# A change to a kernel

A Trainium2 kernel in raw Bass. Each change is traced through the code before it is run; then its result is given, and at the end why.

## The inputs

From the reference program:

~~~python
D_MODEL = 1024
BATCH = 1
SEQ = 512
DEPTH = 2
DEC_BATCH = 8
DEC_SEQ = 16
PAST_LEN = 256
CHUNK = 64
WINDOW = 128
WINDOW_CHUNKS = WINDOW // CHUNK
H_A = 8
KV_A = 2
G_A = H_A // KV_A
HD_A = 64
H_B = 8
Q_LORA = 384
KV_LORA = 256
NOPE_B = 64
ROPE_B = 32
HALF_B = ROPE_B // 2
V_B = 64
ROPE_THETA = 10000.0
N_BUCKETS = 32
MAX_DISTANCE = 128
D_FF = int(math.ceil(8 * D_MODEL / 3 / 256)) * 256
EPS = 1e-6
QBLOCK = 128
NEG = -1e30
SPLITS = [H_A * HD_A, KV_A * HD_A, KV_A * HD_A, Q_LORA, KV_LORA, ROPE_B, D_MODEL, D_MODEL]
D_IN = sum(SPLITS)
SPLIT_IDX = [int(i) for i in np.cumsum(SPLITS)[:-1]]
kernel_name = 'hybrid_swa_sink_mla_streaming_step'
_drawn_inputs = setup_inputs
def setup_inputs(seed: int = 0) -> dict:
    key = jax.random.key(seed)
    ks = jax.random.split(key, 24)
    def nrm(i, shape, scale):
        return jax.random.normal(ks[i], shape, jnp.float32) * scale
    wrows = min(WINDOW, PAST_LEN)
    return {
        'x_prompt': nrm(0, (BATCH, SEQ, D_MODEL), 1.0),
        'x_sample': nrm(1, (DEC_BATCH, DEC_SEQ, D_MODEL), 1.0),
        'cache_a_k': nrm(2, (DEPTH, DEC_BATCH, wrows, KV_A, HD_A), 1.0),
        'cache_a_v': nrm(3, (DEPTH, DEC_BATCH, wrows, KV_A, HD_A), 1.0),
        'cache_b_ckv': nrm(4, (DEPTH, DEC_BATCH, PAST_LEN, KV_LORA), 1.0),
        'cache_b_kpe': nrm(5, (DEPTH, DEC_BATCH, PAST_LEN, ROPE_B), 1.0),
        'rel_table': nrm(6, (N_BUCKETS, H_A), 0.5),
        'g_mix': 1.0 + nrm(7, (DEPTH, D_MODEL), 0.01),
        'w_in': nrm(8, (DEPTH, D_MODEL, D_IN), D_MODEL ** -0.5),
        'sink_a': nrm(9, (DEPTH, H_A), 0.5),
        'g_cq': 1.0 + nrm(10, (DEPTH, Q_LORA), 0.01),
        'w_uq': nrm(11, (DEPTH, Q_LORA, H_B * (NOPE_B + ROPE_B)), Q_LORA ** -0.5),
        'g_ckv': 1.0 + nrm(12, (DEPTH, KV_LORA), 0.01),
        'w_ukv': nrm(13, (DEPTH, KV_LORA, H_B * (NOPE_B + V_B)), KV_LORA ** -0.5),
        'w_oa': nrm(14, (DEPTH, H_A * HD_A, D_MODEL), (H_A * HD_A) ** -0.5),
        'w_ob': nrm(15, (DEPTH, H_B * V_B, D_MODEL), (H_B * V_B) ** -0.5),
        'w_out': nrm(16, (DEPTH, D_MODEL, D_MODEL), D_MODEL ** -0.5),
        'g_ffn': 1.0 + nrm(17, (DEPTH, D_MODEL), 0.01),
        'w_gate': nrm(18, (DEPTH, D_MODEL, D_FF), D_MODEL ** -0.5),
        'w_up': nrm(19, (DEPTH, D_MODEL, D_FF), D_MODEL ** -0.5),
        'w_down': nrm(20, (DEPTH, D_FF, D_MODEL), D_FF ** -0.5),
        'g_final': 1.0 + nrm(21, (D_MODEL,), 0.01),
    }
def setup_inputs(seed=0):
    import zlib
    import numpy as np
    out = dict(_drawn_inputs(seed))
    spreads = {}
    factors = {'g_mix': 5.52,
     'sink_a': 64.0,
     'g_cq': 8.0,
     'g_ckv': 5.74,
     'g_ffn': 5.419,
     'g_final': 30.078}
    for name, (base, spread) in spreads.items():
        noise = np.random.default_rng([zlib.crc32(name.encode()), seed]).standard_normal(out[name].shape)
        drawn = base * np.exp(spread * noise) if base else spread * noise
        out[name] = __import__('jax').numpy.asarray(drawn.astype(out[name].dtype))
    for name, factor in factors.items():
        out[name] = (out[name] * factor).astype(out[name].dtype)
    return out
~~~

## The kernel

This version passes the check below. Parts that the changes do not touch are left out, as marked.

~~~python
import math
from contextlib import ExitStack
import numpy as np
import concourse.bass as bass
from concourse import mybir
F32 = mybir.dt.float32
F32R = mybir.dt.float32r
ALU = mybir.AluOpType
ACT = mybir.ActivationFunctionType
AX = mybir.AxisListType
P = 128
D_MODEL, DEPTH = 1024, 2
# ... lines 13 to 15 left out
H_B, NOPE, ROPE, V_B = 8, 64, 32, 64
# ... lines 17 to 21 left out
T = SEQ + DEC_BATCH * DEC_SEQ
HALF = T // 2
KD = D_MODEL // P
# ... lines 25 to 27 left out
QK_B = NOPE + ROPE
SCALE_A, SCALE_B = HD_A**-0.5, QK_B**-0.5
SEEN = PAST - (PAST // CHUNK - 1) * CHUNK
# ... lines 31 to 37 stand in the diff
A11, S2, A12, S3, S1, A22, S4 = range(7)
N_IN = 12
GATES = 2 * KD
# ... lines 41 to 46 left out
UNIT_OUT = UNIT_MERGE + KD
UNIT_FF = UNIT_OUT + KD
UNIT_DOWN = UNIT_FF + 2 * FF_LEAD
UNITS = UNIT_DOWN + KD * len(FF_PASSES)
# ... lines 51 to 55 left out
TILE_MERGE = TILE_UV + N_QT
TILE_OUT = TILE_MERGE + 2 * KD
TILE_FF = TILE_OUT + KD
TILE_DOWN = TILE_FF + 2 * FF_LEAD
TILES = TILE_DOWN + KD * len(FF_PASSES)
AHEAD_RAW, AHEAD_HI = 4, 2
LEAD = 3
# ... lines 63 to 90 left out
def gate_unit(g, block=0):
    if g < GATES_A:
        return N_IN + g
# ... lines 94 to 99 stand in the diff
def act_block(i):
    p = next(p for p in range(len(FF_PASSES)) if i in pass_pairs(p))
    return i - pass_pairs(p)[0] + (FF_LEAD if p == 0 else 0)
# ... lines 103 to 110 left out
    at, n = {}, 0
# ... lines 112 to 127 left out
    at, n = {}, 0
# ... lines 129 to 152 left out
    def __init__(self, sem, per_layer, first=0):
        self.sem, self.per_layer, self.first, self.n, self.base = sem, per_layer, first, 0, None
    def layer(self, l):
        self.base, self.n = l * self.per_layer + self.first, 0
    def fire(self, ins):
        ins.then_inc(self.sem, 1)
        self.n += 1
        return (self.base if self.base is not None else 0) + self.n
# ... lines 161 to 163 left out
        self.kept, self.each, self.at = self.base, each, self.n
# ... lines 165 to 170 left out
def build(nc, io):
    with ExitStack() as ctx:
        base = (nc.sbuf_base + 31) // 32 * 32
        arena = [base]
        def at(name, shape, dt, offset):
            return nc.alloc_sbuf_tensor_at(name, shape, dt, offset=offset)
# ... lines 177 to 181 left out
        def sem(name):
            return ctx.enter_context(nc.semaphore(name))
        xT = keep("xT", [P, KD, T])
        h_off = arena[0]
        h_hi, h_lo = keep("h_hi", [P, KD, T], F32R), keep("h_lo", [P, KD, T], F32R)
        w_raw = keep("w_raw", [P, 2, KD * P])
        w_hi, w_lo = keep("w_hi", [P, 2, KD * P], F32R), keep("w_lo", [P, 2, KD * P], F32R)
        ident, ones = keep("ident", [P, P]), keep("ones", [P, P])
        rope_cos, rope_sin, rope_sign = keep("rope_cos", [P, T]), keep("rope_sin", [P, T]), keep("rope_sign", [P, 1])
        rstd = keep("rstd", [P, T])
        rstd_off = arena[0]
        rstd_q, rstd_c = keep("rstd_q", [P, T]), keep("rstd_c", [P, T])
        sum_off = arena[0]
        sum_x, sum_c = keep("sum_x", [P, T]), keep("sum_c", [P, T])
# ... lines 196 to 198 left out
        g_norm = keep("g_norm", [P, 2 * DEPTH + 1, KD])
        g_cq, g_ckv = keep("g_cq", [P, DEPTH, KQ]), keep("g_ckv", [P, DEPTH, KC])
        sink_p, sink_s = keep("sink_p", [P, DEPTH, 4]), keep("sink_s", [P, DEPTH, 1])
        eps, warm = keep("eps", [P, 1]), keep("warm", [P, 1])
        nm, sd = keep("nm", [P, 2, 4]), keep("sd", [P, 2, 4])
        den, se, rd = keep("den", [P, 2, 4]), keep("se", [P, 2, 4]), keep("rd", [P, 2, 4])
        rstd5 = keep("rstd5", [P, T // P])
        A0 = arena[0]
# ... lines 207 to 251 left out
        o_hi = at("o_hi", [P, 8, T], F32R, A0 + 2 * KD * T * 4)
        o_lo = at("o_lo", [P, 8, T], F32R, A0 + 3 * KD * T * 4)
        assert A0 + 4 * KD * T * 4 <= H0
# ... lines 255 to 262 stand in the diff
        N0 += KH * HALF * 4
        b2_hi, b2_lo, t12_hi, t12_lo, t34_hi, t34_lo = (
            at(name, [P, KH, T], F32R, N0 + n * KH * T * 4)
# ... lines 266 to 288 left out
        def part_source(i, o):
            if o in part_raw:
                return part_raw[o][:, :]
            unit, half = raw_part[o]
# ... lines 293 to 296 left out
        acc = ctx.enter_context(nc.psum_tensor("acc", [P, 2, 2, 512], F32))
        psS = ctx.enter_context(nc.psum_tensor("psS", [P, 2, 512], F32))
        psU = ctx.enter_context(nc.psum_tensor("psU", [P, 2, 512], F32))
# ... lines 300 to 312 left out
        s_w_hi, s_w_lo, w_started = sem("w_hi_made"), sem("w_lo_made"), sem("unit_started")
        acc_full, s_evac = sem("acc_full"), sem("evacuated")
        s_h, s_xsum, s_csum = sem("h_ready"), sem("xsum_ready"), sem("csum_ready")
        s_sq, s_warm = sem("squared"), sem("table_loaded_early")
        stat_done, s_sqrt = sem("stat_done"), sem("sqrt_done")
# ... lines 318 to 333 left out
        s_sig, s_mix, s_silu, s_act = sem("gate_tanh_done"), sem("mix_ready"), sem("silu_done"), sem("act_ready")
# ... lines 335 to 338 left out
        s_hhi, s_cq_scaled = sem("h_hi_ready"), sem("cq_scaled")
        s_part, s_last, s_final_add, s_final_sq = sem("part_full"), sem("last_x"), sem("final_added"), sem("final_squared")
# ... lines 341 to 346 stand in the diff
        pair_loaded = [[sem(f"pair_loaded{r}{n}") for n in range(2)] for r in range(2)]
        s_product = sem("product_done")
# ... lines 349 to 361 left out
        def two(ap):
            return ap.rearrange("p (a b) -> p a b", a=2)
        def free3(ap):
            return ap.rearrange("p (a b) -> p a b", b=P)
        def wait_alone(engine, sem_, value):
            engine.wait_ge(sem_, value)
            engine.sem_inc(waits_counted, 1)
# ... lines 369 to 520 left out
        def _(pool):
            pool.memset(eps[:, :], EPS).then_inc(consts_made, 1)
            def lows(first, count):
                with pool.Fori(0, count // 2) as i:
                    for s in range(2):
                        pool.wait_ge(s_w_hi, i * 2 + (first + s + 1))
                        pool.wait_ge(w_started, i * 2 + (first + s))
                        pool.tensor_tensor(w_lo[:, s, :], w_raw[:, s, :], w_hi[:, s, :], ALU.subtract).then_inc(s_w_lo, 1)
            def low(n):
                pool.wait_ge(s_w_hi, n + 1)
# ... lines 531 to 551 stand in the diff
                for u in range(2):
                    pool.wait_ge(pair_loaded[raw_of(i)][u], 16 * RAW_USE[now])
                for n, (o, x, y, op) in enumerate(((S1, a21, a22, ALU.add), (S2, part_raw[S1][:, :], a11, ALU.subtract),
# ... lines 555 to 557 left out
                    if now or n:
                        pool.wait_ge(s_sum, 4 * now + (n if n in (0, 1) else n - 1))
                    pool.tensor_tensor(part_raw[o][:, :], x, y, op).then_inc(s_sum, 1)
# ... lines 561 to 569 stand in the diff
            pool.wait_ge(s_xg, KD)
            pool.wait_ge(spread_copied, 1)
            for n, k in enumerate(POOL_Y):
                pool.tensor_tensor(xT[:, k, :], xT[:, k, :], rstd[:, :], ALU.mult).then_inc(s_y_pool, 1)
        @block.scalar
        def _(act):
            sqr, sqt = Signal(s_sq, 5 + 2 * KD, KD), Signal(s_sqrt, 4)
            def high(l, k, i=None, each=0, cols=KD * P):
                slot, pair = k % 2, k // 2
                loaded = l * (16 * UNITS // 2) + 16 * (pair + 1)
                used = l * UNITS + k
                if i is not None:
                    loaded, used = loaded + i * (8 * each), used + i * each
                act.wait_ge(w_loaded[slot], loaded)
                act.wait_ge(w_started, used)
                act.activation(w_hi[:, slot, 0:cols], w_raw[:, slot, 0:cols], ACT.Copy).then_inc(s_w_hi, 1)
            made = [0]
            def part_high(l, i, o):
                now = l * PAIRS + i
                made[0] += 1
                assert made[0] == OPERAND[now, o]
                if o in part_raw:
                    act.wait_ge(s_sum, 4 * now + 1 + (S1, S2, S3, S4).index(o))
                else:
                    unit = raw_part[o][0]
                    act.wait_ge(pair_loaded[raw_of(i)][unit], 16 * RAW_USE[now])
                if i > 0:
                    act.wait_ge(s_product, PRODUCT[now - 1, o])
                elif o == A11:
                    act.wait_ge(acc_full, l * TILES + TILE_FF)
# ... lines 600 to 605 stand in the diff
                    act.wait_ge(s_last_two, now - 1)
                act.wait_ge(s_product, PRODUCT[now, A11])
                act.activation(half_p1[(i + 1) % 2][:, 0:HALF], bank_a[bank_set(i)], ACT.Copy).then_inc(s_p1, 1)
            def silu_first(l, i):
                now = l * PAIRS + i
                act.wait_ge(s_act, l * (D_FF // P) + (FF_LEAD + i))
                act.wait_ge(s_product, PRODUCT[now, A12])
# ... lines 613 to 616 left out
            def act_high(l, i):
                act.wait_ge(s_times, l * PAIRS + i + 1)
# ... lines 619 to 632 stand in the diff
            def lead_high(l, t):
# ... lines 634 to 649 stand in the diff
                part_high(l, 0, A12)
                part_high(l, 0, S3)
# ... lines 652 to 656 left out
            def pass_cycles(l, p):
                pairs, n = pass_pairs(p), FF_PASSES[p]
                for i in pairs:
# ... lines 660 to 671 left out
                    if i < pairs[-1]:
                        part_high(l, i + 1, S2)
                        part_high(l, i + 1, A12)
                        part_high(l, i + 1, S3)
                high(l, UNIT_DOWN + KD * p, cols=n * P)
# ... lines 677 to 686 stand in the diff
                act.activation(warm[:, :], eps[:, :], ACT.Sqrt).then_inc(s_warm, 1)
                act.wait_ge(stat_done, l * 4 + (k + 1))
                sqt.fire(act.activation(two(dst[:, :]), src[:, :, 0:HALF], ACT.Sqrt, bias=eps[:, 0:1], scale=1.0 / n))
            for k in range(KD // 2):
                act.dma_start(xT[:, k, :], io["xT"][:, k, :]).then_inc(x_loaded[k], 16)
            def first_hi(n):
                act.wait_ge(w_loaded[n], 16)
                act.activation(w_hi[:, n, :], w_raw[:, n, :], ACT.Copy).then_inc(s_w_hi, 1)
            def first_square(k):
                act.activation(sq_all[:, k, :], xT[:, k, :], ACT.Square).then_inc(s_sq, 1)
# ... lines 697 to 787 left out
            for l in range(DEPTH):
# ... lines 789 to 829 left out
                for t, (u, block_) in enumerate(UQ_AT):
                    if block_ == 0:
                        high(l, UNIT_UQ + u + 1)
                    if t >= 2:
                        act.wait_ge(acc_full, l * TILES + (TILE_UQ + t + 1))
                        act.activation(two(qB[0:NOPE, 2 * (t - 2) + 1, :]), acc2(t)[NOPE:P], ACT.Copy,
                                       scale=SCALE_B).then_inc(s_nope, 1)
# ... lines 837 to 862 left out
                for k in range(8):
                    act.activation(o_hi[:, k, :], o_all[:, k, :], ACT.Copy).then_inc(s_ohi, 1)
# ... lines 865 to 871 left out
                for c in range(KD):
                    high(l, UNIT_OUT + c + AHEAD_HI)
# ... lines 874 to 881 stand in the diff
                    pass_cycles(l, p)
                    if p < len(FF_PASSES) - 1:
# ... lines 884 to 891 stand in the diff
                        act.activation(warm[:, :], eps[:, :], ACT.Sqrt).then_inc(s_warm, 1)
                        for c in range(KD):
                            if c < KD - 2:
                                high(l, unit + c + 2, cols=n_k * P)
                            for n, (t0, t1) in enumerate([(0, T)] if c < KD - 1 else [(0, CUT), (CUT, T)]):
                                if c < KD - 1:
                                    act.wait_ge(s_evac, l * TILES + (CREDIT + tile + c + 1))
# ... lines 899 to 904 left out
                            if c < KD - 1:
                                act.activation(xT[:, c, :], xT[:, c, :], ACT.Copy,
                                               scale=g_norm[:, 2 * DEPTH, c:c + 1]).then_inc(s_xg, 1)
                    else:
                        for c in range(KD):
                            if c < KD - 1:
                                high(l, unit + c + 2, cols=(n if c < KD - 2 else KD) * P)
# ... lines 912 to 917 stand in the diff
                    sqr.done()
                    sqt.done()
            act.wait_ge(s_tokens, 1)
            act.activation(rstd5[:, :], psU[:, 1, 0:T // P], ACT.Sqrt, bias=eps[:, 0:1], scale=1.0 / D_MODEL).then_inc(s_tok_root, 1)
            act.activation(xT[:, KD - 1, :], xT[:, KD - 1, :], ACT.Copy, scale=g_norm[:, 2 * DEPTH, KD - 1:KD]).then_inc(s_xg, 1)
            act.wait_ge(s_spread_again, 1)
            act.activation(two(rstd[:, :]), acc2(0), ACT.Copy).then_inc(spread_copied, 1)
            for n, k in enumerate(POOL_Y):
                act.wait_ge(s_y_pool, n + 1)
                act.dma_start(io["yT"][:, k, :], xT[:, k, :]).then_inc(y_out, 16)
        @block.tensor
        def _(pe):
            def unit_ready(n):
                pe.wait_ge(s_w_lo, n + 1)
            def tile_free(m):
                pe.wait_ge(s_evac, m + 1)
            def reduce_sum(src, dst):
                for half in range(2):
                    last = pe.matmul(dst[:, half, 0:HALF], ones[:, :], src[:, half * HALF:(half + 1) * HALF],
                                     start=True, stop=True)
                last.then_inc(stat_done, 1)
# ... lines 939 to 941 left out
            def score_a(l, j):
# ... lines 943 to 957 left out
                else:
                    b = j - J_SA
                    t0 = SEQ + b * DEC_SEQ
                    for g in range(KV_A):
# ... lines 962 to 964 left out
                        last = pe.matmul(psS[r, s, SEEN:KEYS_A], q, kT[r, t0:t0 + DEC_SEQ], start=True, stop=True,
                                         skip_group_check=True)
# ... lines 967 to 1054 left out
            def gate_blocks(l, g, blocks):
# ... lines 1056 to 1058 left out
                for k in blocks:
# ... lines 1060 to 1063 left out
                    whi, wlo = w_hi[:, slot, k * P:(k + 1) * P], w_lo[:, slot, k * P:(k + 1) * P]
# ... lines 1065 to 1109 left out
            def pair(l, i, unit, tile_, hi, lo, n_k, last_wait=None):
                for s in range(2):
                    u, m = l * UNITS + (unit + s), l * TILES + (tile_ + s)
                    if i is not None:
                        u, m = u + i * 2, m + i * 2
# ... lines 1115 to 1128 stand in the diff
                            for half in range(2):
                                last = pe.matmul(acc[:, s, half, 0:HALF], w[:, s, k * P:(k + 1) * P],
                                                 x[:, k, half * HALF:(half + 1) * HALF], start=s0, stop=s1)
                                if s0 and half == 0:
                                    last.then_inc(w_started, 1)
                    last.then_inc(acc_full, 1)
            def lead_block(l, s, k, h_seen):
                if k == 0:
                    unit_ready(l * UNITS + s)
                    tile_free(l * TILES + s)
                if s == 0:
                    pe.wait_ge(s_h, h_seen + (k + 1))
                for w, x, s0, s1 in ((w_hi, h_hi, k == 0, False), (w_hi, h_lo, False, False), (w_lo, h_hi, False, k == KD - 1)):
                    for half in range(2):
                        last = pe.matmul(acc[:, s, half, 0:HALF], w[:, s, k * P:(k + 1) * P],
                                         x[:, k, half * HALF:(half + 1) * HALF], start=s0, stop=s1)
                        if s0 and half == 0:
                            last.then_inc(w_started, 1)
# ... lines 1147 to 1157 stand in the diff
            def sum_of_cq(l):
                pe.wait_ge(s_csum, l * 2 + 1)
                pe.wait_ge(s_sqrt, l * 4 + 1)
# ... lines 1161 to 1170 left out
            def passes(m, slot, blocks, starts, last_wait=None, between=None):
                for a, (bi, xh, xl) in enumerate(blocks):
                    final = a == len(blocks) - 1
                    if last_wait is not None and final:
# ... lines 1175 to 1177 left out
                    whi, wlo = w_hi[:, slot, bi * P:(bi + 1) * P], w_lo[:, slot, bi * P:(bi + 1) * P]
                    for w, x, s0, s1 in ((whi, xh, a == 0, False), (whi, xl, False, False), (wlo, xh, False, final)):
                        for half in range(2):
                            last = pe.matmul(acc[:, m % 2, half, 0:HALF], w, x[:, half * HALF:(half + 1) * HALF],
                                             start=s0, stop=s1)
# ... lines 1183 to 1188 stand in the diff
                now, y = l * PAIRS + i, bank_set(i)
                products[0] += 1
                assert products[0] == PRODUCT[now, o]
                first, second = slice(0, HALF), slice(HALF, T)
# ... lines 1193 to 1210 left out
                for k in range(KH):
                    whi, wlo = part_hi[o][:, k * P:(k + 1) * P], part_lo[o][:, k * P:(k + 1) * P]
# ... lines 1213 to 1215 left out
            def last_tiles(l, unit, tile_, n_k):
# ... lines 1217 to 1223 left out
                for part, (t0, t1) in enumerate([(0, CUT), (CUT, T)]):
                    for k in range(n_k):
                        whi, wlo = w_hi[:, s, k * P:(k + 1) * P], w_lo[:, s, k * P:(k + 1) * P]
# ... lines 1227 to 1230 left out
            for l in range(DEPTH):
# ... lines 1232 to 1358 left out
                for p, n in enumerate(FF_PASSES):
                    pairs = pass_pairs(p)
                    unit, tile_ = UNIT_DOWN + KD * p, TILE_DOWN + KD * p
                    for i in pairs:
# ... lines 1363 to 1372 left out
                        if i == pairs[0]:
                            pe.wait_ge(s_evac, l * TILES + (CREDIT + tile_))
                        product(l, i, S1)
                    product(l, pairs[-1], A22)
                    product(l, pairs[-1], S4)
# ... lines 1378 to 1394 stand in the diff
            token_sums(sq[:, (KD - 1) % 2, :], 0, CUT // P, False, True)
            pe.wait_ge(s_final_sq, KD + 1)
            token_sums(sq[:, (KD - 1) % 2, :], CUT // P, T // P, False, True).then_inc(s_tokens, 1)
# ... lines 1398 to 1404 left out
        def _(dve):
# ... lines 1406 to 1409 left out
            chain = signal("chain", dve_chain, N_CHAIN)
# ... lines 1411 to 1428 left out
            def then(s, ins, alone=False):
                v = s.fire(ins)
                if alone:
                    wait_alone(dve, s.sem, v)
                else:
                    dve.wait_ge(s.sem, v)
# ... lines 1435 to 1472 left out
            def invert(l, k, t, alone=False):
                dve.wait_ge(s_sqrt, l * 4 + (k + 1))
                then(chain, dve.reciprocal(t[:, :], t[:, :]), alone)
# ... lines 1476 to 1562 left out
            def low(l, n, cols):
                dve.wait_ge(s_w_hi, l * UNITS + (n + 1))
                dve.tensor_tensor(w_lo[:, n % 2, 0:cols], w_raw[:, n % 2, 0:cols], w_hi[:, n % 2, 0:cols],
                                  ALU.subtract).then_inc(s_w_lo, 1)
# ... lines 1567 to 1592 left out
            def last_two(l, i):
# ... lines 1594 to 1596 left out
                dve.wait_ge(s_product, PRODUCT[now, S4])
                dve.tensor_tensor(four[:, 1:3, :], banks_bd[bank_set(i)], two(half_p1[(i + 1) % 2][:, :]), ALU.add).then_inc(s_last_two, 1)
            def times(l, i):
# ... lines 1600 to 1604 left out
                dve.tensor_tensor(halves(0), halves(0), halves(1), ALU.mult).then_inc(s_times, 1)
            def act_low(l, i):
                dve.wait_ge(s_times, l * PAIRS + i + 1)
# ... lines 1608 to 1635 stand in the diff
            def lead_scale(l, t):
                dve.wait_ge(s_silu, l * FF_LEAD + (t + 1))
                then(chain, dve.tensor_tensor(half_p1[0][:, :], half_p1[0][:, :], rstd[:, :], ALU.mult))
            def lead_up(l, t):
                fill(l, TILE_FF + 2 * t + 1)
                then(evac, dve.tensor_tensor(two(half_p1[0][:, :]), acc2(TILE_FF + 2 * t + 1), two(half_p1[0][:, :]), ALU.mult))
            def lead_low(l, t):
# ... lines 1643 to 1659 stand in the diff
                part_low(l, 0, S2)
                part_low(l, 0, A12)
# ... lines 1662 to 1668 left out
            def pass_cycles(l, p):
# ... lines 1670 to 1691 left out
                low(l, UNIT_DOWN + KD * p, n * P)
                last_two(l, pairs[-1])
# ... lines 1694 to 1701 stand in the diff
                    if c < KD - 1:
                        fill(l, tile_ + c)
                        then(evac, dve.tensor_tensor(two(xT[:, c, :]), acc2(tile_ + c), two(xT[:, c, :]), ALU.add))
                        low_next(c)
                        if c > 0:
                            dve.wait_ge(s_final_sq, c + 1)
                            dve.tensor_tensor(sum_x[:, :], sum_x[:, :], sq[:, c % 2, :], ALU.add).then_inc(s_final_add, 1)
# ... lines 1709 to 1714 left out
            for l in range(DEPTH):
# ... lines 1716 to 1808 left out
                with dve.Fori(0, KD // 2) as i:
# ... lines 1810 to 1812 left out
                    for cc in range(2):
                        pair = tmp[2 * cc:2 * cc + 2]
                        dve.wait_ge(gates_in[cc], l * (16 * KD) + i * 32 + 32)
                        for q in range(2):
                            dve.wait_ge(acc_full, l * TILES + i * 4 + (TILE_MERGE + 2 * cc + q + 1))
# ... lines 1818 to 1821 left out
                        lo = mix_lo[:, bass.ds(i * 2 + cc, 1), :].rearrange("p a t -> p (a t)")
                        then(chain, dve.tensor_scalar(hi, pair[0][:, :], 0.5, None, ALU.mult))
# ... lines 1824 to 1842 stand in the diff
                    pass_cycles(l, p)
                    if p < len(FF_PASSES) - 1:
                        for c in range(KD):
# ... lines 1846 to 1860 stand in the diff
            dve.reciprocal(rstd5[:, :], rstd5[:, :]).then_inc(s_tok_inv, 1)
            dve.wait_ge(s_tok_inv, 1)
            dve.tensor_tensor(free3(diag[:, :]), ident[:, :].unsqueeze(1).to_broadcast([P, T // P, P]),
                              rstd5[:, :].unsqueeze(2).to_broadcast([P, T // P, P]), ALU.mult).then_inc(s_diag, 1)
            dve.wait_ge(s_spread_rstd, 1)
            dve.wait_ge(s_xg, KD)
            for a, b in DVE_Y:
# ... lines 1868 to 1874 stand in the diff
    nb = N_BUCKETS // 2
    exact = nb // 2
# ... lines 1877 to 1882 left out
def _rope_tables():
    pos = np.concatenate([np.arange(SEQ), np.tile(PAST + np.arange(DEC_SEQ), DEC_BATCH)]).astype(np.float32)
    half = ROPE // 2
# ... lines 1886 to 1891 left out
def _weight_units(w_in, w_uq, w_ukv, w_oa, w_ob, w_out, w_gate, w_up, w_down):
# ... lines 1893 to 1896 left out
    for l in range(DEPTH):
# ... lines 1898 to 1915 left out
        half = ROPE // 2
        tiles = [wq[..., NOPE:NOPE + half], wq[..., NOPE + half:]] + [wq[:, :, h:h + 2, :NOPE] for h in range(0, H_B, 2)]
        for (u, first), w in zip(UQ_AT, tiles):
# ... lines 1919 to 2021 left out
~~~

## The check

Each version is built for the chip and then run in the instruction-level simulator with its race detector on. The run must end, and the outputs must be finite and agree with the reference within bounds. A version can fail by a data race, a semaphore race, a deadlock, NaN or inf, wrong values, a read of memory that it has not written, or a refusal by the build. The simulator fills memory that was never written with NaN and refuses most reads of bytes that still belong to an earlier tile. The race detector takes semaphore waits and drains, with what follows from them, as order. Queue order serves between TensorE's matmuls and transposes, except in the row-tile case below; on another engine it does not order a compute instruction's write after an earlier compute instruction's read, whatever the distance. It also counts as data races, when nothing orders them, two engines on one PSUM bank and 32-partition quadrant, reads included; two matmuls from different row tiles of one tiling mode into one bank and quadrant; and two Pool instructions in which different Q7 cores both read or both write the same 16 partitions, the cores being counted from each operand's start partition. A wait on an engine's compute instruction covers its earlier compute instructions. Most reads of SBUF or PSUM bytes last written under another tensor's name are refused, padding included.

## Change 1, to the kernel above

~~~diff
--- before.py
+++ after.py
@@ -31,7 +31,7 @@
 KEYS_A = SEEN + DEC_SEQ
 KEYS_B = PAST + DEC_SEQ
 REL = 192
-FF_PASSES = [5, 5, 4, 4, 4]
+FF_PASSES = [5, 4, 4, 4, 5]
 FF_LEAD = 3
 PAIRS = D_FF // P - FF_LEAD
 KH = KD // 2
@@ -94,6 +94,12 @@
     return UNIT_GB + g - GATES_A + (g > GATE_SB or (g == GATE_SB and block >= KD // 2))
 def gate_acc(g):
     return 1 if g in (GATES_A - 1, GATES - 1) else 0
+LOW_ORDER = [(0, 0), (1, 0), (0, 2), (2, 0), (1, 2), (3, 0), (2, 2), (3, 2)]
+HIGH_ORDER = LOW_ORDER
+def nlo_count(l, k, n):
+    return l * 4 * KH + 2 * LOW_ORDER.index((k, 2 * ((n - 1) // 2))) + (n - 1) % 2 + 1
+def nhi_count(l, k, n):
+    return l * 4 * KH + 2 * HIGH_ORDER.index((k, 2 * ((n - 1) // 2))) + (n - 1) % 2 + 1
 def pass_pairs(p):
     first = sum(FF_PASSES[:p]) - FF_LEAD if p else 0
     return range(first, sum(FF_PASSES[:p + 1]) - FF_LEAD)
@@ -255,8 +261,11 @@
         diag = at("diag", [P, T], F32, A0 + 2 * KD * T * 4)
         n_act = max(FF_PASSES)
         act_hi, act_lo = at("act_hi", [P, n_act, T], F32R, A0), at("act_lo", [P, n_act, T], F32R, A0 + n_act * T * 4)
-        norm_a, norm_b = at("norm_a", [P, T], F32, A0 + 3 * T * 4), at("norm_b", [P, T], F32, A0 + 4 * T * 4)
-        mixed_12, mixed_34 = (at(f"mixed{n}", [P, T], F32, A0 + (n_act + 3 + n) * T * 4) for n in range(2))
+        spare = [sum_off, sum_off + T * 4, sum_off + 2 * T * 4, sum_off + 3 * T * 4,
+                 A0 + 3 * T * 4, A0 + 4 * T * 4, A0 + (n_act + 3) * T * 4, A0 + (n_act + 4) * T * 4]
+        norm_a, norm_b = ([at(f"norm_{n}{b}", [P, T], F32, spare[4 * b + i]) for b in range(2)] for i, n in enumerate("ab"))
+        mixed_12, mixed_34 = ([at(f"mixed_{n}{b}", [P, T], F32, spare[4 * b + 2 + i]) for b in range(2)] for i, n in enumerate("12"))
+        lead_diag = at("lead_diag", [P, T], F32, spare[2])
         b11_lo = at("b11_lo", [P, KH, HALF], F32R, rstd_off)
         N0 = A0 + 2 * n_act * T * 4
         b11_hi = at("b11_hi", [P, KH, HALF], F32R, N0)
@@ -341,6 +350,7 @@
         s_tokens, s_tok_root, s_tok_inv = sem("token_sums"), sem("token_roots"), sem("token_rstd")
         s_diag, s_spread_rstd = sem("diag_ready"), sem("rstd_spread")
         s_spread_again, spread_copied = sem("rstd_spread_again"), sem("rstd_copied")
+        s_lead_diag, s_lead_spread, s_lead_copied = sem("lead_diag_ready"), sem("lead_rstd_spread"), sem("lead_rstd_copied")
         s_norm, s_mixed = sem("normed_rows"), sem("mixed_rows")
         s_nhi, s_nlo = sem("norm_hi_ready"), sem("norm_lo_ready")
         s_sum, s_part_hi, s_part_lo = sem("weights_summed"), sem("weight_part_hi"), sem("weight_part_lo")
@@ -531,21 +541,25 @@
                 pool.wait_ge(w_started, n)
                 pool.tensor_tensor(w_lo[:, n % 2, :], w_raw[:, n % 2, :], w_hi[:, n % 2, :], ALU.subtract).then_inc(s_w_lo, 1)
             def mix_rows(l, k):
-                n = (l * KH + k) * 4
-                a1, a2 = norm_a[:, 0:HALF], norm_a[:, HALF:T]
-                b1, b2 = norm_b[:, 0:HALF], norm_b[:, HALF:T]
+                n, y = (l * KH + k) * 4, k % 2
+                a1, a2 = norm_a[y][:, 0:HALF], norm_a[y][:, HALF:T]
+                b1, b2 = norm_b[y][:, 0:HALF], norm_b[y][:, HALF:T]
                 pool.wait_ge(s_norm, (l * KH + k) * 2 + 2)
+                if k >= 2:
+                    pool.wait_ge(s_nlo, nlo_count(l, k - 2, 4))
                 if n:
-                    pool.wait_ge(s_nlo, n)
                     pool.wait_ge(s_mixed, n)
-                pool.tensor_tensor(mixed_12[:, 0:HALF], a2, a1, ALU.subtract).then_inc(s_mixed, 1)
-                pool.tensor_tensor(mixed_34[:, 0:HALF], b2, a2, ALU.subtract).then_inc(s_mixed, 1)
+                pool.tensor_tensor(mixed_12[y][:, 0:HALF], a2, a1, ALU.subtract).then_inc(s_mixed, 1)
+                pool.tensor_tensor(mixed_34[y][:, 0:HALF], b2, a2, ALU.subtract).then_inc(s_mixed, 1)
                 pool.wait_ge(s_mixed, n + 1)
-                pool.tensor_tensor(mixed_12[:, HALF:T], b2, mixed_12[:, 0:HALF], ALU.subtract).then_inc(s_mixed, 1)
+                pool.tensor_tensor(mixed_12[y][:, HALF:T], b2, mixed_12[y][:, 0:HALF], ALU.subtract).then_inc(s_mixed, 1)
                 pool.wait_ge(s_mixed, n + 3)
-                pool.tensor_tensor(mixed_34[:, HALF:T], b1, mixed_12[:, HALF:T], ALU.subtract).then_inc(s_mixed, 1)
+                pool.tensor_tensor(mixed_34[y][:, HALF:T], b1, mixed_12[y][:, HALF:T], ALU.subtract).then_inc(s_mixed, 1)
             def sums(l, i):
                 now = l * PAIRS + i
+                if i == 0:
+                    pool.wait_ge(s_nlo, nlo_count(l, 2, 4))
+                    pool.wait_ge(s_mixed, (l + 1) * 4 * KH)
                 src = raw[raw_of(i)]
                 a11, a12 = src[:, 0, 0:KH * P], src[:, 0, KH * P:KD * P]
                 a21, a22 = src[:, 1, 0:KH * P], src[:, 1, KH * P:KD * P]
@@ -561,9 +575,11 @@
             for l in range(DEPTH):
                 first = 2 if l == 0 else 0
                 lows(l * UNITS + first, UNIT_FF + 2 - first)
-                for k in range(KH):
+                for k in range(KH - 1):
                     low(l * UNITS + (UNIT_FF + 2 + k))
                     mix_rows(l, k)
+                mix_rows(l, KH - 1)
+                low(l * UNITS + (UNIT_FF + KH + 1))
                 for p in range(len(FF_PASSES)):
                     for i in pass_pairs(p):
                         sums(l, i)
@@ -600,6 +616,8 @@
                 else:
                     act.wait_ge(acc_full, l * TILES + TILE_DOWN)
                 act.activation(part_hi[o][:, :], part_source(i, o), ACT.Copy).then_inc(s_part_hi, 1)
+            def next_high(n, c):
+                act.activation(h_hi[:, c, :], xT[:, c, :], ACT.Copy, scale=g_norm[:, n, c:c + 1]).then_inc(s_hhi, 1)
             def p1_copy(l, i):
                 now = l * PAIRS + i
                 if now >= 2:
@@ -619,14 +637,22 @@
                 act.activation(two(act_hi[:, act_block(i), :]), halves(0), ACT.Copy).then_inc(s_ahi, 1)
             def norm_high(l, k):
                 act.wait_ge(s_norm, (l * KH + k) * 2 + 1)
-                act.activation(b11_hi[:, k, :], norm_a[:, 0:HALF], ACT.Copy).then_inc(s_nhi, 1)
+                act.activation(b11_hi[:, k, :], norm_a[k % 2][:, 0:HALF], ACT.Copy).then_inc(s_nhi, 1)
                 act.wait_ge(s_norm, (l * KH + k) * 2 + 2)
-                act.activation(b2_hi[:, k, :], norm_b[:, :], ACT.Copy).then_inc(s_nhi, 1)
+                act.activation(b2_hi[:, k, :], norm_b[k % 2][:, :], ACT.Copy).then_inc(s_nhi, 1)
             def mixed_high(l, k):
                 act.wait_ge(s_mixed, (l * KH + k) * 4 + 3)
-                act.activation(t12_hi[:, k, :], mixed_12[:, :], ACT.Copy).then_inc(s_nhi, 1)
+                act.activation(t12_hi[:, k, :], mixed_12[k % 2][:, :], ACT.Copy).then_inc(s_nhi, 1)
                 act.wait_ge(s_mixed, (l * KH + k) * 4 + 4)
-                act.activation(t34_hi[:, k, :], mixed_34[:, :], ACT.Copy).then_inc(s_nhi, 1)
+                act.activation(t34_hi[:, k, :], mixed_34[k % 2][:, :], ACT.Copy).then_inc(s_nhi, 1)
+            def lead_root(l):
+                act.wait_ge(s_warm, l * 4 + 3)
+                act.activation(warm[:, :], eps[:, :], ACT.Sqrt).then_inc(s_warm, 1)
+                act.wait_ge(stat_done, l * 4 + 4)
+                sqt.fire(act.activation(rstd5[:, :], psU[:, 1, 0:T // P], ACT.Sqrt, bias=eps[:, 0:1], scale=1.0 / D_MODEL))
+                act.wait_ge(s_lead_spread, l + 1)
+                act.activation(two(rstd[:, :]), psS[:, :, 0:HALF], ACT.Copy).then_inc(s_lead_copied, 1)
+                high(l, UNIT_FF + 2)
             def lead_silu(l, t):
                 act.wait_ge(s_evac, l * TILES + (CREDIT + TILE_FF + 2 * t + 1))
                 act.activation(half_p1[0][:, :], half_p1[0][:, :], ACT.Silu).then_inc(s_silu, 1)
@@ -634,16 +660,21 @@
                 act.wait_ge(s_evac, l * TILES + (CREDIT + TILE_FF + 2 * t + 2))
                 act.activation(act_hi[:, t, :], half_p1[0][:, :], ACT.Copy).then_inc(s_ahi, 1)
             def lead_pairs(l):
-                for t in range(FF_LEAD):
-                    if t < FF_LEAD - 1:
-                        norm_high(l, 2 * t)
-                        high(l, UNIT_FF + 2 * t + 2)
-                        lead_silu(l, t)
-                        mixed_high(l, 2 * t)
-                        high(l, UNIT_FF + 2 * t + 3)
-                        norm_high(l, 2 * t + 1)
-                        lead_high(l, t)
-                        mixed_high(l, 2 * t + 1)
+                norm_high(l, 0)
+                lead_silu(l, 0)
+                norm_high(l, 1)
+                high(l, UNIT_FF + 3)
+                mixed_high(l, 0)
+                lead_high(l, 0)
+                norm_high(l, 2)
+                high(l, UNIT_FF + 4)
+                lead_silu(l, 1)
+                mixed_high(l, 1)
+                norm_high(l, 3)
+                high(l, UNIT_FF + 5)
+                lead_high(l, 1)
+                mixed_high(l, 2)
+                mixed_high(l, 3)
                 part_high(l, 0, A11)
                 lead_silu(l, FF_LEAD - 1)
                 part_high(l, 0, S2)
@@ -677,10 +708,9 @@
                 silu_second(l, pairs[-1])
                 high(l, UNIT_DOWN + KD * p + 1, cols=n * P)
                 act_high(l, pairs[-1])
-            def before_pass(l, p):
-                if p < len(FF_PASSES):
-                    for o in (A11, S2, A12, S3, S1, A22, S4):
-                        part_high(l, pass_pairs(p)[0], o)
+            def before_pass(l, p, c):
+                for o in {2: (A11, S2), 3: (A12, S3), 4: (S1, A22), 5: (S4,)}.get(c, ()):
+                    part_high(l, pass_pairs(p)[0], o)
             def root(l, k, src, dst, n):
                 if l * 4 + k > 0:
                     act.wait_ge(s_warm, l * 4 + k)
@@ -874,8 +904,9 @@
                     act.wait_ge(s_evac, l * TILES + (CREDIT + TILE_OUT + c + 1))
                     if c >= 3:
                         act.wait_ge(s_h, l * 2 * KD + (KD + c - 1))
+                    next_high(l * 2 + 1, c)
                     sqr.fire(act.activation(sum_x[:, :] if c == 0 else sq[:, c % 2, :], xT[:, c, :], ACT.Square))
-                root(l, 3, psS, rstd, D_MODEL)
+                lead_root(l)
                 lead_pairs(l)
                 for p, n in enumerate(FF_PASSES):
                     unit, tile = UNIT_DOWN + KD * p, TILE_DOWN + KD * p
@@ -884,8 +915,7 @@
                         for c in range(KD):
                             if c < KD - 2:
                                 high(l, unit + c + 2, cols=n * P)
-                            if c == 4:
-                                before_pass(l, p + 1)
+                            before_pass(l, p + 1, c)
                     elif l == DEPTH - 1:
                         n_k = n
                         act.wait_ge(s_warm, DEPTH * 4)
@@ -912,6 +942,7 @@
                             act.wait_ge(s_evac, l * TILES + (CREDIT + tile + c + 1))
                             if c >= 3:
                                 act.wait_ge(s_h, l * 2 * KD + (2 * KD + c - 1))
+                            next_high(l * 2 + 2, c)
                             sqr.fire(act.activation(sum_x[:, :] if c == 0 else sq[:, c % 2, :], xT[:, c, :], ACT.Square))
                         high(l, unit + KD + 1)
                 if l < DEPTH - 1:
@@ -1115,14 +1146,25 @@
                     unit_ready(u)
                     tile_free(m)
                     passes(tile_ + s, s, [(k, hi[:, k, :], lo[:, k, :]) for k in range(n_k)], True, last_wait)
+            def token_sums(src, first, last_, start, stop):
+                for j in range(first, last_):
+                    out = pe.matmul(psU[:, 1, j:j + 1], src[:, j * P:(j + 1) * P], ones[:, 0:1], start=start and j == first,
+                                    stop=stop, skip_group_check=True)
+                return out
             def first_pair(l, unit, tile_, h_seen, sums):
                 for s in range(2):
                     unit_ready(l * UNITS + (unit + s))
                     tile_free(l * TILES + (tile_ + s))
                     for k in range(KD):
-                        if s == 0 and k == KD - 2:
+                        if s == 0 and k == KD - 3:
                             pe.wait_ge(s_xsum, sums)
-                            reduce_sum(sum_x, psS)
+                            token_sums(sum_x, 0, T // P, True, True).then_inc(stat_done, 1)
+                        if s == 1 and k == 0:
+                            pe.wait_ge(s_lead_diag, l + 1)
+                            for half in range(2):
+                                last = pe.matmul(psS[:, half, 0:HALF], ones[:, :], lead_diag[:, half * HALF:(half + 1) * HALF],
+                                                 start=True, stop=True)
+                            last.then_inc(s_lead_spread, 1)
                         if s == 0:
                             pe.wait_ge(s_h, h_seen + (k + 1))
                         for w, x, s0, s1 in ((w_hi, h_hi, k == 0, False), (w_hi, h_lo, False, False), (w_lo, h_hi, False, k == KD - 1)):
@@ -1147,11 +1189,12 @@
                 if k == KD - 1:
                     last.then_inc(acc_full, 1)
             def lead_pair(l, h_seen):
-                for k in range(KD + LEAD):
+                lag = LEAD if l == 0 else KD
+                for k in range(KD + lag):
                     if k < KD:
                         lead_block(l, 0, k, h_seen)
-                    if k >= LEAD:
-                        lead_block(l, 1, k - LEAD, h_seen)
+                    if k >= lag:
+                        lead_block(l, 1, k - lag, h_seen)
             def sum_of_x(l):
                 pe.wait_ge(s_xsum, l * 2 + 1)
                 reduce_sum(sum_x, psS)
@@ -1183,6 +1226,27 @@
                             if starts:
                                 last.then_inc(w_started, 1)
                                 starts = False
+                last.then_inc(acc_full, 1)
+            def down_block(s, k, final):
+                whi, wlo = w_hi[:, s, k * P:(k + 1) * P], w_lo[:, s, k * P:(k + 1) * P]
+                for w, x, s0, s1 in ((whi, act_hi, k == 0, False), (whi, act_lo, False, False), (wlo, act_hi, False, final)):
+                    for half in range(2):
+                        last = pe.matmul(acc[:, s, half, 0:HALF], w, x[:, k, half * HALF:(half + 1) * HALF], start=s0, stop=s1)
+                return last
+            def first_down(l, unit, tile_, n, seen):
+                u, m = l * UNITS + unit, l * TILES + tile_
+                wait_alone(pe, s_act, seen - 1)
+                for s in range(2):
+                    unit_ready(u + s)
+                    tile_free(m + s)
+                    for k in range(n - 1):
+                        last = down_block(s, k, False)
+                    if s == 0:
+                        last.then_inc(w_started, 1)
+                pe.wait_ge(s_act, seen)
+                down_block(0, n - 1, True).then_inc(acc_full, 1)
+                wait_alone(pe, acc_full, m + 1)
+                last = down_block(1, n - 1, True)
                 last.then_inc(acc_full, 1)
             products = [0]
             def product(l, i, o):
@@ -1378,17 +1442,12 @@
                     if len(pairs) > 1:
                         pe.wait_ge(s_last_two, l * PAIRS + pairs[-1])
                     seen = l * (D_FF // P) + sum(FF_PASSES[:p + 1])
-                    wait_alone(pe, s_act, seen - 1)
+                    first_down(l, unit, tile_, n, seen)
                     whole = p < len(FF_PASSES) - 1 or l < DEPTH - 1
-                    with pe.Fori(0, KD // 2 - (0 if whole else 1)) as i:
-                        pair(l, i, unit, tile_, act_hi, act_lo, n, (s_act, seen))
+                    with pe.Fori(0, KD // 2 - (1 if whole else 2)) as i:
+                        pair(l, i, unit + 2, tile_ + 2, act_hi, act_lo, n)
                     if not whole:
                         last_tiles(l, unit + KD - 2, tile_ + KD - 2, n)
-            def token_sums(src, first, last_, start, stop):
-                for j in range(first, last_):
-                    out = pe.matmul(psU[:, 1, j:j + 1], src[:, j * P:(j + 1) * P], ones[:, 0:1], start=start and j == first,
-                                    stop=stop, skip_group_check=True)
-                return out
             pe.wait_ge(s_final_add, KD - 2)
             token_sums(sum_x, 0, T // P, True, False)
             pe.wait_ge(s_final_sq, KD)
@@ -1608,28 +1667,35 @@
                 dve.wait_ge(s_ahi, l * (D_FF // P) + (FF_LEAD + i + 1))
                 actr.fire(dve.tensor_tensor(two(act_lo[:, act_block(i), :]), halves(0), two(act_hi[:, act_block(i), :]), ALU.subtract))
             def norm(l, k):
-                for n, dst in enumerate((norm_a, norm_b)):
-                    if l or k:
-                        dve.wait_ge(s_nlo, (l * KH + k) * 4)
-                        dve.wait_ge(s_mixed, (l * KH + k) * 4)
+                y = k % 2
+                for n, dst in enumerate((norm_a[y], norm_b[y])):
+                    if k >= 2:
+                        dve.wait_ge(s_nlo, nlo_count(l, k - 2, 2))
+                        dve.wait_ge(s_mixed, (l * KH + k - 1) * 4)
                     row = k + n * KH
-                    dve.scalar_tensor_tensor(dst[:, :], xT[:, row, :], g_norm[:, l * 2 + 1, row:row + 1], rstd[:, :],
+                    dve.scalar_tensor_tensor(two(dst[:, :]), two(xT[:, row, :]), g_norm[:, l * 2 + 1, row:row + 1], psS[:, :, 0:HALF],
                                              ALU.mult, ALU.mult).then_inc(s_norm, 1)
             def norm_low(l, k):
-                n = (l * KH + k) * 4
                 dve.wait_ge(s_norm, (l * KH + k) * 2 + 2)
-                dve.wait_ge(s_nhi, n + 1)
-                dve.tensor_tensor(b11_lo[:, k, :], norm_a[:, 0:HALF], b11_hi[:, k, :], ALU.subtract).then_inc(s_nlo, 1)
-                dve.wait_ge(s_nhi, n + 2)
-                dve.tensor_tensor(b2_lo[:, k, :], norm_b[:, :], b2_hi[:, k, :], ALU.subtract).then_inc(s_nlo, 1)
+                dve.wait_ge(s_nhi, nhi_count(l, k, 1))
+                dve.tensor_tensor(b11_lo[:, k, :], norm_a[k % 2][:, 0:HALF], b11_hi[:, k, :], ALU.subtract).then_inc(s_nlo, 1)
+                dve.wait_ge(s_nhi, nhi_count(l, k, 2))
+                dve.tensor_tensor(b2_lo[:, k, :], norm_b[k % 2][:, :], b2_hi[:, k, :], ALU.subtract).then_inc(s_nlo, 1)
             def mixed_low(l, k):
-                n = (l * KH + k) * 4
-                dve.wait_ge(s_nhi, n + 3)
-                dve.tensor_tensor(t12_lo[:, k, :], mixed_12[:, :], t12_hi[:, k, :], ALU.subtract).then_inc(s_nlo, 1)
-                dve.wait_ge(s_nhi, n + 4)
-                dve.tensor_tensor(t34_lo[:, k, :], mixed_34[:, :], t34_hi[:, k, :], ALU.subtract).then_inc(s_nlo, 1)
+                dve.wait_ge(s_nhi, nhi_count(l, k, 3))
+                dve.tensor_tensor(t12_lo[:, k, :], mixed_12[k % 2][:, :], t12_hi[:, k, :], ALU.subtract).then_inc(s_nlo, 1)
+                dve.wait_ge(s_nhi, nhi_count(l, k, 4))
+                dve.tensor_tensor(t34_lo[:, k, :], mixed_34[k % 2][:, :], t34_hi[:, k, :], ALU.subtract).then_inc(s_nlo, 1)
+            def lead_root(l):
+                dve.wait_ge(s_sqrt, l * 4 + 4)
+                then(chain, dve.reciprocal(rstd5[:, :], rstd5[:, :]))
+                dve.tensor_tensor(free3(lead_diag[:, :]), ident[:, :].unsqueeze(1).to_broadcast([P, T // P, P]),
+                                  rstd5[:, :].unsqueeze(2).to_broadcast([P, T // P, P]), ALU.mult).then_inc(s_lead_diag, 1)
+                dve.wait_ge(s_lead_copied, l + 1)
             def lead_gate(l, t):
                 fill(l, TILE_FF + 2 * t)
+                if t == 0:
+                    dve.wait_ge(s_lead_copied, l + 1)
                 if t:
                     dve.wait_ge(s_act, l * (D_FF // P) + t)
                 then(evac, dve.tensor_tensor(two(half_p1[0][:, :]), acc2(TILE_FF + 2 * t), two(rstd[:, :]), ALU.mult))
@@ -1643,17 +1709,26 @@
                 dve.wait_ge(s_ahi, l * (D_FF // P) + (t + 1))
                 then(actr, dve.tensor_tensor(act_lo[:, t, :], half_p1[0][:, :], act_hi[:, t, :], ALU.subtract))
             def lead_pairs(l):
-                for t in range(FF_LEAD - 1):
-                    norm(l, 2 * t)
-                    lead_gate(l, t)
-                    norm_low(l, 2 * t)
-                    mixed_low(l, 2 * t)
-                    norm(l, 2 * t + 1)
-                    lead_scale(l, t)
-                    lead_up(l, t)
-                    lead_low(l, t)
-                    norm_low(l, 2 * t + 1)
-                    mixed_low(l, 2 * t + 1)
+                norm(l, 0)
+                lead_gate(l, 0)
+                norm_low(l, 0)
+                norm(l, 1)
+                norm_low(l, 1)
+                lead_scale(l, 0)
+                lead_up(l, 0)
+                lead_low(l, 0)
+                mixed_low(l, 0)
+                norm(l, 2)
+                norm_low(l, 2)
+                lead_gate(l, 1)
+                mixed_low(l, 1)
+                norm(l, 3)
+                norm_low(l, 3)
+                lead_scale(l, 1)
+                lead_up(l, 1)
+                lead_low(l, 1)
+                mixed_low(l, 2)
+                mixed_low(l, 3)
                 lead_gate(l, FF_LEAD - 1)
                 part_low(l, 0, A11)
                 lead_scale(l, FF_LEAD - 1)
@@ -1694,8 +1769,8 @@
                 times(l, pairs[-1])
                 low(l, UNIT_DOWN + KD * p + 1, n * P)
                 act_low(l, pairs[-1])
-            def before_pass(l, p):
-                for o in (A11, S2, A12, S3, S1, A22, S4):
+            def before_pass(l, p, c):
+                for o in {2: (A11, S2), 3: (A12, S3), 4: (S1, A22), 5: (S4,)}.get(c, ()):
                     part_low(l, pass_pairs(p)[0], o)
             def final(l, tile_, low_next):
                 for c in range(KD):
@@ -1824,19 +1899,21 @@
                         then(mix, dve.scalar_tensor_tensor(lo, pair[0][:, :], 0.5, hi, ALU.mult, ALU.subtract))
                     for name in each:
                         sig[name].leave(KD // 2)
-                def residual(c, m, k_sq, g):
+                def residual(c, m, k_sq, g, seen=None, weights=None):
                     fill(l, m)
                     then(evac, dve.tensor_tensor(two(xT[:, c, :]), acc2(m), two(xT[:, c, :]), ALU.add),
                          alone=g is None and c == KD - 1)
                     if g is None:
                         return
-                    then(chain, dve.tensor_scalar(h_hi[:, c, :], xT[:, c, :], g, None, ALU.mult))
+                    if weights is not None:
+                        low(l, *weights)
                     if c > 0:
                         add_square(l, k_sq, c, sum_x, xsum if c == KD - 1 else chain)
+                    dve.wait_ge(s_hhi, seen)
                     then(hr, dve.scalar_tensor_tensor(h_lo[:, c, :], xT[:, c, :], g, h_hi[:, c, :], ALU.mult, ALU.subtract))
                 for c in range(KD):
-                    residual(c, TILE_OUT + c, 5 + c, g_norm[:, l * 2 + 1, c:c + 1])
-                invert(l, 3, rstd)
+                    residual(c, TILE_OUT + c, 5 + c, g_norm[:, l * 2 + 1, c:c + 1], (2 * l + 1) * KD + c + 1)
+                lead_root(l)
                 lead_pairs(l)
                 for p, n in enumerate(FF_PASSES):
                     tile_, unit = TILE_DOWN + KD * p, UNIT_DOWN + KD * p
@@ -1846,15 +1923,13 @@
                             residual(c, tile_ + c, None, None)
                             if c < KD - 2:
                                 low(l, unit + c + 2, n * P)
-                            if c == 4:
-                                before_pass(l, p + 1)
+                            before_pass(l, p + 1, c)
                     elif l == DEPTH - 1:
                         final(l, tile_, lambda c: low(l, unit + c + 2, n * P) if c < KD - 2 else None)
                     else:
                         for c in range(KD):
-                            residual(c, tile_ + c, 5 + KD + c, g_norm[:, l * 2 + 2, c:c + 1])
-                            if c < KD - 2:
-                                low(l, unit + c + 2, n * P)
+                            residual(c, tile_ + c, 5 + KD + c, g_norm[:, l * 2 + 2, c:c + 1], (2 * l + 2) * KD + c + 1,
+                                     (unit + c + 2, n * P) if c < KD - 2 else None)
                 for name, s in sig.items():
                     assert l == DEPTH - 1 or s.n == s.per_layer, (name, s.n, s.per_layer)
             dve.wait_ge(s_tok_root, 1)
@@ -1868,7 +1943,7 @@
                 for k in range(a, b):
                     last = dve.tensor_tensor(two(xT[:, k, :]), two(xT[:, k, :]), psS[:, :, 0:HALF], ALU.mult)
                 last.then_inc(s_y, 1)
-N_CHAIN = 243
+N_CHAIN = 227
 PROLOGUE_CHAIN = KD - 2
 def _rel_onehot():
     rel = np.arange(REL) - (WINDOW - 1)
~~~

### Trace

1. Hunks in order.
- `FF_PASSES` becomes [5,4,4,4,5].
- `LOW_ORDER`, `nlo_count` and `nhi_count` number s_nlo and s_nhi.
- `norm_*` and `mixed_*` become pairs over `spare`; `lead_diag` sits at `spare[2]`.
- Three new semaphores are added for the lead root.
- Pool: `mix_rows` is double-buffered, `sums` waits at i == 0, and the last `low` follows `mix_rows`.
- ACT: `next_high` writes h_hi (s_hhi), `lead_root` is new, `lead_pairs` is reordered, and `before_pass` is split over c = 2..5.
- PE: `token_sums` goes into psU bank 1, the spread into psS, and `lead_pair` gets a lag. `first_down` replaces the first trip of `pair` (acc, w_started, acc_full).
- DVE: `norm` reads psS, `lead_root` is new, `residual` is reordered, and N_CHAIN is 227.

2. Pass sizes. 5+4+4+4+5 = 22 = D_FF/P, since D_FF is 2816. `n_act` stays 5, so the regions keep their size. Pass 0 uses act blocks 0..4. `norm_*[1]` lies on act_hi blocks 3 and 4, and `mixed_*[1]` on act_lo blocks 3 and 4. The lead writes only blocks 0..2. No overlap during the lead.

3. Order tables. DVE's sequence is norm_low 0, 1, mixed_low 0, norm_low 2, mixed_low 1, norm_low 3, mixed_low 2, 3. ACT's high sequence is the same. Both equal `LOW_ORDER`. `nlo_count(0,0,4)` = 2·2+1+1 = 6, which is the second low of mixed_low(0). Correct.

4. Are the row slots free when reused? `norm(l,2)` waits s_nlo ≥ 2 and s_mixed ≥ 4, covering the DVE and Pool reads of k = 0. ACT's reads are covered because each low waited for s_nhi. `mix_rows(l,2)` waits s_nlo ≥ 6, and k = 3 waits `nlo_count(l,1,4)` = 10, emitted by mixed_low(1). Closed.

5. The spare bytes. `norm_a[0]` is sum_x. PE's read of it precedes stat_done, then s_sqrt, then DVE. `lead_diag` is read by PE before s_lead_spread, then ACT's s_lead_copied, then DVE's `norm`, then Pool's write to `mixed_12[0]`. The declaration at `sum_off + 2*T*4` is left out, so what lies there is not decided here.

6. PSUM in the lead root. `token_sums` starts only its first column. The Trainium skill's PSUM page says `first_mm` clears the bits of the whole bank on the written quadrants, so the later columns overwrite. ACT reads psU after stat_done. ACT reads psS after s_lead_spread, and DVE reads it only after `dve.wait_ge(s_lead_copied, l + 1)`, so the two never meet. `norm` has one PSUM tensor input, which VectorE may take. Values: ones.T @ lead_diag gives rstd per token. Sound.

7. Can the lead deadlock? PE waits s_xsum at s == 0, k == 5. That needs only residual(7)'s evacuation and square. ACT's high(UNIT_FF+1) at c = 7 needs unit UNIT_FF started, which happens at k = 0. Spread comes before unit UNIT_FF+1 starts, and ACT's high(UNIT_FF+2) follows the copy. In `lead_pairs`, high(UNIT_FF+3) needs UNIT_FF+2 started, which needs Pool's `low` and lead_gate(0), both earlier. high(UNIT_FF+4) needs lead_up(0). high(UNIT_FF+5) needs Pool's low(UNIT_FF+4), which comes after mix_rows(1), and also lead_gate(1). All are available.

8. h_hi and counts. `next_high` writes h_hi column c after s_evac for that tile, which follows all earlier PE readers. `residual` waits s_hhi ≥ (2l+1)·8+c+1; the 8 from the prologue are in lines left out. N_CHAIN is per layer: layer 0 loses 8 chain fires at TILE_OUT and 8 at its last pass, and 243−16 = 227. `invert` is replaced by one chain fire in `lead_root`. It agrees.

9. `first_down`, l = 0, p = 0, n = 5, with u = UNIT_DOWN and m = TILE_DOWN. At s = 0: unit_ready(u), tile_free(m), blocks 0..3, then `if s == 0: last.then_inc(w_started, 1)`. At s = 1: unit_ready(u+1), tile_free(m+1), blocks 0..3, and no increment. After `pe.wait_ge(s_act, seen)` come `down_block(0, n - 1, True).then_inc(acc_full, 1)`, `wait_alone(pe, acc_full, m + 1)`, `down_block(1, ...)` and `last.then_inc(acc_full, 1)`. `down_block` increments nothing itself, and `wait_alone` increments only `waits_counted`. So acc_full gains 2 and w_started gains 1 for two units.

10. Did the replaced code give two? `pair` called `passes(..., True, last_wait)` for s = 0 and s = 1, and `passes` fires `last.then_inc(w_started, 1)` once, on its first matmul, each time. So the replaced trip gave 2. The remaining Fori starts at `unit + 2` with KD//2−1 trips and gives 6. The pass now yields 7 starts for 8 units.

11. Who waits on the missing count? ACT at c = 0 of pass 0 runs `high(l, unit + c + 2, cols=n * P)`. Inside, `used = l * UNITS + k`, here UNIT_DOWN+2, then `act.wait_ge(w_started, used)`. Could the count before the pass exceed UNIT_DOWN? That many units have started, one increment each, in `lead_block`, `first_pair`, `pair` and the rest; high(UNIT_DOWN) and high(UNIT_DOWN+1) were timed by the same count. After `first_down` the value is UNIT_DOWN+1, one short.

12. Can a later start make it up? The next increment is in `pair` at unit+2, behind `unit_ready(u)`: s_w_lo ≥ UNIT_DOWN+3. That is DVE's `low(l, unit + 2, n * P)`, which begins with `dve.wait_ge(s_w_hi, l * UNITS + (n + 1))`. The s_w_hi increment is ACT's activation behind the w_started wait. So ACT waits for PE, PE for DVE, and DVE for ACT. No other engine's printed code increments w_started. The cycle holds on every schedule.

13. Remaining places. For l = 1, `lag` = KD runs unit 0 whole and then unit 1, with starts in the right order. `before_pass` moved to c = 2..5 matches on ACT and DVE: (A11,S2), (A12,S3), (S1,A22), (S4). Its high(unit+4) needs unit+3 started, which would be fed by residual(1) in a live run. The pair loads it relies on are in lines left out. `sums` at i == 0 waits s_nlo 14 in layer 0, supplied by mixed_low(2). None of these fails earlier than step 12.

14. Weighing. The lead rework and row double-buffering close on their waits. The certain fault is the missing w_started increment for the second unit of `first_down`, met in the first down pass of layer 0. ACT, DVE and PE stop there for good. The forecast is a hang.

Verdict before the run: it deadlocks (chance of passing: 4 in 100).

### Result

The version deadlocked.

~~~text
DeadlockException: Deadlock detected!
simulate(): machine quiescent with 8 timeline(s) still parked — deadlock:
  Core 0: ACT waits for PE, PE waits for PL, PL waits for SP, SP waits for ACT.
  The program has branches, so an instruction said to be still to come may never run.
  Core 0: ACT is stuck at I-2824 (Activation, kernel.py:601): unit_started (Sem120) is 57 and must be >= 58. PE I-8013 (Matmult, kernel.py:1224) would add 1, but comes 1 instruction after I-8012, where PE is stuck; 69 more instructions would add to it.
  Core 0: PE is stuck at I-8012 (EventSemaphore, just before kernel.py:1224): w_lo_made (Sem119) is 58 and must be >= 59. PL I-1705 (TensorTensor, kernel.py:538) would add 1, but comes 148 instructions after I-1470, where PL is stuck; 83 more instructions would add to it.
  Core 0: PL is stuck at I-1470 (EventSemaphore, just before kernel.py:574): pair_loaded00 (Sem206) is 16 and must be >= 32. SP I-568 (DMACopy, kernel.py:398) would add 16, but comes 9 instructions after I-555, where SP is stuck; 16 more instructions would add to it.
  Core 0: SP is stuck at I-555 (EventSemaphore, just before kernel.py:392): w_hi_made (Sem118) is 58 and must be >= 59. ACT I-2824 (Activation, kernel.py:601) would add 1, but ACT is stuck at it; 133 more instructions would add to it.
  Core 0: DVE is stuck at I-16851 (TensorTensor, kernel.py:1624): w_hi_made (Sem118) is 58 and must be >= 59. ACT I-2824 (Activation, kernel.py:601) would add 1, but ACT is stuck at it
~~~

## Trying a fix

Steps 9 to 12 found this: unit_started stands at 57, so UNIT_DOWN is 56 and ACT wants 58 for unit 58. The missing increment must follow `down_block(0, n - 1, True)`, the last reader of slot 0, which the `acc_full` wait already covers.

~~~diff
--- before.py
+++ after.py
@@ -1247,4 +1247,5 @@
                 down_block(0, n - 1, True).then_inc(acc_full, 1)
                 wait_alone(pe, acc_full, m + 1)
+                pe.sem_inc(w_started, 1)
                 last = down_block(1, n - 1, True)
                 last.then_inc(acc_full, 1)
~~~

Each `first_down` now counts two starts, so a full pass gives 8 and unit 58 can be converted. The added increment comes after the wait that covers unit 56's last matmul and its start increment, so ACT cannot overwrite slot 0 early and the increments stay ordered. The main risk is a fault behind the hang, in the spread `before_pass`, the later passes or layer 1, where left-out load order matters. Chance of passing: 87 in 100.

The patched version passed the check.

The run confirms that one start increment after the `acc_full` wait clears the hang and leaves no race or wrong value that the check reports; the patched version was not run on a chip. The patch cures the fault. Its new increment stands behind a wait that was already there, so it gives up no overlap and no part of the change. The printed code shows no other place to mend.

## Why change 1 failed

The deciding rule is code arithmetic: each unit that a later `high` counts owes one increment of `w_started`, since `high` asks for `used = l * UNITS + k`. Before the change, `passes` paid it for both units of a trip, on the unit's first matmul, and that matmul followed the earlier unit's last read of its slot in queue order. A chip would hang too, since the wait can never be met; the Trainium skill's page on debugging hangs names unsatisfiable semaphore waits as a cause.

The trace in hindsight. The forecast was right, by the real cause. Steps 9 to 12 decided it, and they hold. Step 12's hop through DVE is confirmed by I-16851, although the message's headline circle runs through PL and SP. Step 5 on the bytes after `sum_off`, step 8 on the s_hhi prologue count and step 13 on the pair loads rested on left-out lines. The patched version keeps those lines, so its pass in the simulator settles these doubts there. The runs showed no second fault.

To carry over. When a hand-written first trip replaces one iteration of a helper, count each semaphore's increments per unit against the helper's. Place the restored one after the last read of the slot that it lets another engine overwrite, on a later matmul or behind a wait or an explicit drain that covers that read.
